# Input normalisation for the first 256 tokens: raw transposes with the row scale applied afterwards, and new ACT, DVE and Pool instruction orders for the prologue

A Trainium2 kernel in Tile, reviewed for correctness before it was run.

## The reference

~~~python
import jax, jax.numpy as jnp
from jax import lax
import numpy as np
D_MODEL = 1024
BATCH = 1
SEQ = 512
DEPTH = 1
CHUNK = 64
ROPE_THETA = 10000.0
RMS_EPS = 1e-6
NEG_INF = -1e30
A_HEADS = 8
A_HEAD_DIM = 64
A_WIDTH = A_HEADS * A_HEAD_DIM
IDX_HEADS = 8
IDX_DIM = 64
IDX_ROPE_DIM = 32
TOPK_MAX = 256
SPARSE_Q_BLOCK = 32
B_HEADS = 8
B_NOPE_DIM = 64
B_ROPE_DIM = 32
B_QK_DIM = B_NOPE_DIM + B_ROPE_DIM
B_V_DIM = 64
B_WIDTH = B_HEADS * B_V_DIM
Q_LORA = 384
KV_LORA = 256
DENSE_Q_BLOCK = 128
D_MIX = A_WIDTH + B_WIDTH
IN_SPLITS = (A_WIDTH, A_WIDTH, A_WIDTH, A_WIDTH, IDX_HEADS * IDX_DIM, IDX_DIM, IDX_HEADS,
             Q_LORA, KV_LORA, B_ROPE_DIM, B_WIDTH)
D_IN = 4 * A_WIDTH + IDX_HEADS * IDX_DIM + IDX_DIM + IDX_HEADS + Q_LORA + KV_LORA + B_ROPE_DIM + B_WIDTH
kernel_name = "hybrid_dsa_mla_parallel_heads"
def rms_norm(x, g):
    xf = x.astype(jnp.float32)
    y = xf * lax.rsqrt(jnp.mean(xf * xf, axis=-1, keepdims=True) + RMS_EPS)
    return (y * g.astype(jnp.float32)).astype(x.dtype)
def rope(x, pos):
    d = x.shape[-1]
    half = d // 2
    freqs = jnp.power(ROPE_THETA, -jnp.arange(half, dtype=jnp.float32) * 2.0 / d)
    ang = pos.astype(jnp.float32)[:, None] * freqs[None, :]
    cos = jnp.cos(ang)[None, :, None, :]
    sin = jnp.sin(ang)[None, :, None, :]
    xf = x.astype(jnp.float32)
    x1, x2 = xf[..., :half], xf[..., half:]
    return jnp.concatenate([x1 * cos - x2 * sin, x2 * cos + x1 * sin], axis=-1).astype(x.dtype)
def chunk_limit(pos):
    return (pos // CHUNK + 1) * CHUNK
def indexer_sparse_attention(q, k, v, q_idx, k_idx, w_idx, pos):
    B, S, H, dh = q.shape
    topk = min(TOPK_MAX, S // 4)
    nblk = S // SPARSE_Q_BLOCK
    key_pos = jnp.arange(S, dtype=jnp.int32)
    idx_scale = (IDX_DIM * IDX_HEADS) ** -0.5
    att_scale = dh ** -0.5
    def to_blocks(a):
        return jnp.moveaxis(a.reshape(B, nblk, SPARSE_Q_BLOCK, *a.shape[2:]), 1, 0)
    def block(args):
        qb, qib, wb, pb = args
        limit = chunk_limit(pb)
        rel = jax.nn.relu(jnp.einsum('bqhd,bsd->bqhs', qib, k_idx).astype(jnp.float32))
        score = jnp.einsum('bqhs,bqh->bqs', rel, wb.astype(jnp.float32)) * idx_scale
        admissible = key_pos[None, :] < limit[:, None]
        score = jnp.where(admissible[None], score, NEG_INF)
        _, sel = lax.top_k(score, topk)
        valid = sel < limit[None, :, None]
        k_sel = jax.vmap(lambda kb, ib: kb[ib])(k, sel)
        v_sel = jax.vmap(lambda vb, ib: vb[ib])(v, sel)
        logits = jnp.einsum('bqhd,bqkhd->bhqk', qb, k_sel).astype(jnp.float32) * att_scale
        logits = jnp.where(valid[:, None], logits, NEG_INF)
        p = jax.nn.softmax(logits, axis=-1).astype(v.dtype)
        return jnp.einsum('bhqk,bqkhd->bqhd', p, v_sel)
    out = lax.map(block, (to_blocks(q), to_blocks(q_idx), to_blocks(w_idx),
                          pos.reshape(nblk, SPARSE_Q_BLOCK)))
    return jnp.moveaxis(out, 0, 1).reshape(B, S, H, dh)
def chunk_causal_attention(q, k, v, pos):
    B, S, H, dq = q.shape
    dv = v.shape[-1]
    nblk = S // DENSE_Q_BLOCK
    scale = dq ** -0.5
    def block(args):
        qb, pb = args
        logits = jnp.einsum('bqhd,bshd->bhqs', qb, k).astype(jnp.float32) * scale
        mask = pos[None, :] < chunk_limit(pb)[:, None]
        logits = jnp.where(mask[None, None], logits, NEG_INF)
        p = jax.nn.softmax(logits, axis=-1).astype(v.dtype)
        return jnp.einsum('bhqs,bshd->bqhd', p, v)
    qbl = jnp.moveaxis(q.reshape(B, nblk, DENSE_Q_BLOCK, H, dq), 1, 0)
    out = lax.map(block, (qbl, pos.reshape(nblk, DENSE_Q_BLOCK)))
    return jnp.moveaxis(out, 0, 1).reshape(B, S, H, dv)
def setup_inputs(seed: int = 0) -> dict:
    key = jax.random.key(seed)
    ks = jax.random.split(key, 12)
    f32 = jnp.float32
    def gain(k, n):
        return 1.0 + 0.02 * jax.random.normal(k, (DEPTH, n), f32)
    x = jax.random.normal(ks[0], (BATCH, SEQ, D_MODEL), f32)
    norm_gain = gain(ks[1], D_MODEL)
    w_in = jax.random.normal(ks[2], (DEPTH, D_MODEL, D_IN), f32) * D_MODEL ** -0.5
    a_q_norm = gain(ks[3], A_HEAD_DIM)
    a_k_norm = gain(ks[4], A_HEAD_DIM)
    b_q_latent_norm = gain(ks[5], Q_LORA)
    b_kv_latent_norm = gain(ks[6], KV_LORA)
    w_uq = jax.random.normal(ks[7], (DEPTH, Q_LORA, B_HEADS * B_QK_DIM), f32) * Q_LORA ** -0.5
    w_ukv = jax.random.normal(ks[8], (DEPTH, KV_LORA, B_HEADS * (B_NOPE_DIM + B_V_DIM)), f32) * KV_LORA ** -0.5
    b_q_norm = gain(ks[9], B_QK_DIM)
    b_k_norm = gain(ks[10], B_QK_DIM)
    w_out = jax.random.normal(ks[11], (DEPTH, D_MIX, D_MODEL), f32) * D_MIX ** -0.5
    return {"x": x, "norm_gain": norm_gain, "w_in": w_in, "a_q_norm": a_q_norm,
            "a_k_norm": a_k_norm, "b_q_latent_norm": b_q_latent_norm,
            "b_kv_latent_norm": b_kv_latent_norm, "w_uq": w_uq, "w_ukv": w_ukv,
            "b_q_norm": b_q_norm, "b_k_norm": b_k_norm, "w_out": w_out}
def reference(x, norm_gain, w_in, a_q_norm, a_k_norm, b_q_latent_norm, b_kv_latent_norm,
              w_uq, w_ukv, b_q_norm, b_k_norm, w_out):
    B, S, _ = x.shape
    pos = jnp.arange(S, dtype=jnp.int32)
    offsets = [int(o) for o in np.cumsum(IN_SPLITS)[:-1]]
    h = x
    for l in range(DEPTH):
        xn = rms_norm(h, norm_gain[l])
        proj = xn @ w_in[l]
        (q_a, k_a, v_a, g_a, q_i, k_i, w_i,
         c_q, c_kv, k_rope, g_b) = jnp.split(proj, offsets, axis=-1)
        q_a = rope(rms_norm(q_a.reshape(B, S, A_HEADS, A_HEAD_DIM), a_q_norm[l]), pos)
        k_a = rope(rms_norm(k_a.reshape(B, S, A_HEADS, A_HEAD_DIM), a_k_norm[l]), pos)
        v_a = v_a.reshape(B, S, A_HEADS, A_HEAD_DIM)
        q_i = q_i.reshape(B, S, IDX_HEADS, IDX_DIM)
        q_i = jnp.concatenate([rope(q_i[..., :IDX_ROPE_DIM], pos), q_i[..., IDX_ROPE_DIM:]], axis=-1)
        k_i = k_i[:, :, None, :]
        k_i = jnp.concatenate([rope(k_i[..., :IDX_ROPE_DIM], pos), k_i[..., IDX_ROPE_DIM:]], axis=-1)[:, :, 0, :]
        o_a = indexer_sparse_attention(q_a, k_a, v_a, q_i, k_i, w_i, pos)
        q_b = (rms_norm(c_q, b_q_latent_norm[l]) @ w_uq[l]).reshape(B, S, B_HEADS, B_QK_DIM)
        kv = (rms_norm(c_kv, b_kv_latent_norm[l]) @ w_ukv[l]).reshape(B, S, B_HEADS, B_NOPE_DIM + B_V_DIM)
        k_nope, v_b = kv[..., :B_NOPE_DIM], kv[..., B_NOPE_DIM:]
        k_rope_h = jnp.broadcast_to(k_rope[:, :, None, :], (B, S, B_HEADS, B_ROPE_DIM))
        k_b = jnp.concatenate([k_nope, k_rope_h], axis=-1)
        q_b = rms_norm(q_b, b_q_norm[l])
        k_b = rms_norm(k_b, b_k_norm[l])
        q_b = jnp.concatenate([q_b[..., :B_NOPE_DIM], rope(q_b[..., B_NOPE_DIM:], pos)], axis=-1)
        k_b = jnp.concatenate([k_b[..., :B_NOPE_DIM], rope(k_b[..., B_NOPE_DIM:], pos)], axis=-1)
        o_b = chunk_causal_attention(q_b, k_b, v_b, pos)
        mixed = jnp.concatenate([o_a.reshape(B, S, A_WIDTH) * jax.nn.silu(g_a),
                                 o_b.reshape(B, S, B_WIDTH) * jax.nn.silu(g_b)], axis=-1)
        h = h + mixed @ w_out[l]
    return h
_drawn_inputs = setup_inputs
def setup_inputs(seed=0):
    import zlib
    import numpy as np
    out = dict(_drawn_inputs(seed))
    spreads = {}
    factors = {'norm_gain': 6.317,
     'a_q_norm': 8.0,
     'a_k_norm': 8.0,
     'b_q_latent_norm': 8.0,
     'b_kv_latent_norm': 8.0,
     'b_q_norm': 8.0,
     'b_k_norm': 8.0}
    for name, (base, spread) in spreads.items():
        noise = np.random.default_rng([zlib.crc32(name.encode()), seed]).standard_normal(out[name].shape)
        drawn = base * np.exp(spread * noise) if base else spread * noise
        out[name] = __import__('jax').numpy.asarray(drawn.astype(out[name].dtype))
    for name, factor in factors.items():
        out[name] = (out[name] * factor).astype(out[name].dtype)
    return out
~~~

## The kernel before

This version passed the check below.

Parts that the change does not touch are left out, as marked.

~~~python
from contextlib import ExitStack
import numpy as np
import concourse.bass as bass
import concourse.tile as tile
from concourse import mybir
from concourse._compat import with_exitstack
F32 = mybir.dt.float32
F32R = mybir.dt.float32r
AF = mybir.ActivationFunctionType
OP = mybir.AluOpType
AX = mybir.AxisListType
S = 512
D = 1024
NT = S // 128
EPS = 1e-6
NEG = -1e30
TOPK = 128
COL = {"q_a": 0, "k_a": 512, "v_a": 1024, "g_a": 1536, "q_i": 2048, "k_i": 2560,
       "c_q": 2632, "c_kv": 3016, "k_rope": 3272, "g_b": 3304}
def constants():
    pos = np.arange(S, dtype=np.float32)
    def table(d):
        half = d // 2
        freqs = np.power(10000.0, -np.arange(half) * 2.0 / d).astype(np.float32)
        ang = (pos[:, None] * freqs[None, :]).astype(np.float64)
        c, s = np.cos(ang), np.sin(ang)
        t = np.stack([np.concatenate([c, c], 1), np.concatenate([-s, s], 1)], 1)
        return t.reshape(NT, 128, 2, d).transpose(1, 2, 0, 3).reshape(128, -1).astype(np.float32)
    q = np.arange(128)
    mask = np.where((q[None, :] // 64) <= (q[:, None] // 64), 0.0, NEG).astype(np.float32)
    wide = np.concatenate([np.zeros((128, 384), np.float32), mask], 1)
    return np.ascontiguousarray(
        np.concatenate([table(64), table(32), np.eye(128, dtype=np.float32), wide], 1))
AHEAD = 8
BANKS = {"mm": 3, "tr": 2, "sc": 2, "pv": 1}
LAG_KI = 7500
LAG_SMALL = 2500
LAG_QI = 3000
LAG_SCALE = 4200
LAG_QA = 6800
LAG_KA = 10500
KEEP_SMALL = 1
KEEP_QI = 5
KEEP_GATE = 9
KEEP_QK = 9
KEEP_LATENT = 9
KEEP_EXP = 4
KEEP_UP = 4
WARM = 11
TK = (2, 5, 5, 13, 12, 6)
I0, I1, I2 = 9, 5, 20
B0, B1, B2, B3, B4 = 9, 84, 23, 11, 7
F0 = 6
A0, A1, OA = 2, 62, 18
W_A = (3, 2, 2)
STEPS_B = [("q", 0, 3), ("t", 1, 2), ("q", 0, 2), ("v", -2, 0), ("p", -1, 0), ("q", 0, 1), ("v", -2, 1),
           ("t", 1, 1), ("q", 0, 0), ("p", -1, 1), ("t", 1, 0), ("p", -1, 2)]
STEPS_A = [("q", 0, 3), ("q", 0, 2), ("v", -2, 0), ("v", -2, 1), ("q", 0, 1), ("p", -1, 1), ("p", -1, 0),
           ("q", 0, 0), ("p", -1, 2)]
DRAIN_B = [("p", 0, 2), ("v", -1, 0), ("p", 0, 0), ("v", -1, 1), ("p", 0, 1), ("v", 0, 0), ("v", 0, 1)]
DRAIN_A = [("v", -1, 0), ("p", 0, 0), ("v", -1, 1), ("p", 0, 1), ("v", 0, 0), ("p", 0, 2), ("v", 0, 1)]
TURN_BANK = ("pv", "tr", "tr")
PT_BANK_B = ("tr", "mm", "tr")
PT_BANK_A = ("mm", "tr", "tr")
Z_POOL_B, Z_POOL_A = (1, 3), (3, 0)
@with_exitstack
def layer(ctx: ExitStack, tc: tile.TileContext, x, norm_gain, w_in, a_q_norm, a_k_norm, b_q_latent,
          b_kv_latent, w_uq, w_ukv, b_q_norm, b_k_norm, w_out, cst, out):
    nc = tc.nc
    P = ctx.enter_context(tc.tile_pool(name="sb", bufs=1))
    PS = ctx.enter_context(tc.tile_pool(name="ps", bufs=1, space=bass.MemoryType.PSUM))
    ctx.enter_context(tc.manual_schedule(engines={mybir.EngineType.PE}))
    E = lambda e: nc.gpsimd if e == "P" else nc.vector
    BUFS = {"tmp": 5, "sml": 12, "b8": 4, "qk8": 4, "V": 2, "gm": 11, "bq": 2, "pt2": 4, "pt1": 4, "wst": 3, "wh": 9,
            "wl": 9, "z0": 2, "z1": 2, "z2": 2, "z3": 2, "m8": 4}
    def sb(tag, shape, dt=F32, name=None):
        return P.tile(list(shape), dt, name=name or tag, tag=tag, bufs=BUFS[tag])
    def tmp(shape=(128, 512)):
        return sb("tmp", shape)
    def small(n):
        return sb("sml", (128, n))
    def psum(tag):
        return PS.tile([128, 512], F32, name=tag, tag=tag, bufs=BANKS[tag])
    def f32(ap):
        return ap.bitcast(F32)
    def rows(ap, n):
        return bass.AP(tensor=ap.tensor, offset=ap.offset, ap=[[0, 128], [1, n]])
    def tok(t):
# ... lines 89 to 97 left out
    def later(ns, fn, served=False):
        waiting.append((clock[0] + ns, len(waiting), fn, served))
    def serve(served=True):
        due = [w for w in waiting if w[0] <= clock[0] and w[3] == served]
# ... lines 102 to 117 left out
    def take(g, n):
        for _ in range(n):
            if next(g, None) is None:
                return
            yield 1
    def weave(*streams):
        live = [[g, n, 0] for g, n in streams]
        while live:
            s = min(live, key=lambda e: e[2] / e[1])
            if next(s[0], None) is None:
                live.remove(s)
            s[2] += 1
            tick()
    def low(g, offset):
        while True:
            with tc.high_priority(offset=-offset):
                if next(g, None) is None:
                    return
            yield 1
# ... lines 137 to 147 left out
    xv = x.rearrange("(t p) d -> p t d", p=128)
    xin = [sb("qk8", (128, 2, D), name=f"xin{i}") for i in range(2)]
    ident = P.tile([128, 128], F32, name="ident")
    grow = sb("z0", (128, 128), name="grow")
    wst = sb("qk8", (128, 8, 104), name="smw")
    wv = w_in.rearrange("(k p) c -> p k c", p=128)
    SWH, SWL = sb("V", (128, 8, 104), F32R, "swh"), sb("V", (128, 8, 104), F32R, "swl")
    for t in range(NT):
        nc.sync.dma_start(xin[t // 2][:, t % 2], xv[:, t])
    for a in range(0, 8, 4):
        ks = slice(a, a + 4)
        nc.sync.dma_start(wst[:, ks, 0:32], wv[:, ks, 3272:3304])
        nc.sync.dma_start(wst[:, ks, 32:104], wv[:, ks, 2560:2632])
    nc.gpsimd.memset(ident, 1.0)
    nc.gpsimd.affine_select(ident, ident, pattern=[[-1, 128]], compare_op=OP.is_equal, fill=0.0, base=0, channel_multiplier=1)
    nhalf = P.tile([128, 8], F32, name="nhalf")
    nc.gpsimd.memset(nhalf, -0.5)
    epsc = P.tile([128, 1], F32, name="epsc")
    nc.gpsimd.memset(epsc, EPS)
    def rsqrt(dst, src):
        return nc.gpsimd.tensor_tensor(dst, src, nhalf[:, :src.shape[-1]], op=OP.pow)
    copies, subs, dsubs, used = [], [], [], [0]
    def after(v, u):
        tc.add_manual_dep(v.ins, u.ins.name, mybir.DependencyInfo(
            mybir.DependencyClass.NoSync, mybir.DependencyReason.DATA), reason="order")
    def chain(*ins):
        for v, u in zip(ins[1:], ins):
            after(v, u)
    zero = sb("pt2", (128, 512), name="zero")
    nc.vector.memset(zero, 0.0)
    warm = psum("tr")
    for _ in range(WARM):
        matmul(warm, zero[:, 0:128].bitcast(F32R), zero.bitcast(F32R), True, True)
    wake = P.tile([128, 1], F32, name="wake")
    wake_ = nc.scalar.activation(wake, epsc, AF.Square)
    for d in (nc.scalar.dma_start(grow[0:8], norm_gain.rearrange("(k p) -> k p", p=128)),
              nc.scalar.dma_start(grow[8:11], b_q_latent.rearrange("(k p) -> k p", p=128)),
              nc.scalar.dma_start(grow[11:13], b_kv_latent.rearrange("(k p) -> k p", p=128))):
        after(d, wake_)
    def first(ins, m):
        for c in copies[used[0] + 1 + m:]:
            after(c, ins)
    plan, where, done = [], {}, []
    IN = {"q_a": 0, "k_a": 512, "v_a": 1024, "g_a": 1536, "q_i": 2048, "g_b": 3304}
    def weight(name, eng="P", high="A"):
        part = None
        if "/" in name:
            name, part = name.split("/")
        if name in IN:
            w, k0, k1, c, n = w_in, 0, 8, IN[name], 512
        elif name == "c_q":
            w, k0, k1, c, n = w_in, 0, 8, 2632, 384
        elif name == "c_kv":
            w, k0, k1, c, n = w_in, 0, 8, 3016, 256
        elif name[:3] == "ukv":
            w, k0, k1, c, n = w_ukv, 0, 2, 512 * int(name[3]), 512
        elif name[:2] == "uq":
            w, k0, k1, c, n = w_uq, 0, 3, 384 * int(name[2]), 384
        else:
# ... lines 207 to 209 left out
        if part:
            a, b = part.split(":")
            ks = ks[int(a):int(b)]
        for i, k in enumerate(ks):
            where[name, k - k0] = len(plan)
            plan.append((w, k, c, n, eng[i % len(eng)], high[i % len(high)]))
    def chunk(w, k, c, n, eng, he):
        st = sb("gm" if len(done) < 8 else "wst", (128, n), name="wst")
# ... lines 218 to 220 left out
        if he == "A":
            copies.append(nc.scalar.copy(h, st))
        else:
            E(he).tensor_copy(h, st)
        i = E(eng).tensor_tensor(l, st, f32(h), op=OP.subtract)
        (subs if eng == "P" else dsubs).append(i)
        return h, l
    def wt(name, i):
        j = where[name, i]
        used[0] = max(used[0], j)
        while len(done) < min(len(plan), j + AHEAD):
            done.append(chunk(*plan[len(done)]))
        return done[j]
    weight("q_i", "PPPD")
# ... lines 235 to 237 left out
        weight(n, "P")
    for n in ("g_a", "q_a", "k_a", "v_a", "ob0", "ob1", "oa0", "oa1", "oz0", "oz1"):
        weight(n, *{'oa1': ('PPPD', 'AD'), 'oz1': ('PPPD',)}.get(n, "P"))
    def tok_jobs(name, nk, lh, ll, n, tiles, use, c=0, mm3=mm3):
        def job(t):
            def step(a, k):
                h, l = wt(name, k)
                mm3(a[:, :n], lh(k)[:, tok(t)], ll(k)[:, tok(t)], h[:, c:c + n], l[:, c:c + n], k == 0, k == nk - 1)
            return nk, step, lambda a: use(t, a)
        return [job(t) for t in tiles]
    def feat_jobs(name, nk, rh, rl, tiles, use):
        def job(c, m):
            def step(a, k):
                h, l = name(k) if callable(name) else wt(name, k)
                mm3(a[:m], h[:, c:c + m], l[:, c:c + m], rh(k), rl(k), k == 0, k == nk - 1)
            return nk, step, lambda a: use((c, m), a)
        return [job(c, m) for c, m in tiles]
    def stream(jobs, group=2, banks=("mm",), skew=True):
        order, start = [], 0
        for i, (nk, _, _) in enumerate(jobs):
            s = start if skew else start - start % nk
            order += [(s + k, i, k) for k in range(nk)]
            start += nk / group if skew in (True, False) else skew
        acc = {}
        for _, i, k in sorted(order):
            nk, step, use = jobs[i]
            if k == 0:
                acc[i] = psum(banks[i % len(banks)])
            step(acc[i], k)
            if k == nk - 1:
                use(acc.pop(i))
            yield 1
    gains = P.tile([128, 13], F32, name="gains")
    XH = [sb("b8", (128, 4, S), F32R, f"xh{i}") for i in range(2)]
    XL = [sb("b8", (128, 4, S), F32R, f"xl{i}") for i in range(2)]
    def xh(k):
        return XH[k // 4][:, k % 4]
    def xl(k):
        return XL[k // 4][:, k % 4]
    SQ, TTR, POW, SCL = {}, {}, {}, {}
    for t in range(NT):
        xt = xin[t // 2][:, t % 2]
        r = small(4)
        sq = tmp(), tmp()
        SQ[t] = nc.scalar.activation(sq[0], xt[:, 0:512], AF.Square, scale=D ** -0.5, accum_out=r[:, 0:1])
        TTR[t] = nc.vector.tensor_tensor_reduce(sq[1], xt[:, 512:], xt[:, 512:], 1.0 / D, EPS, OP.mult, OP.add, r[:, 1:2])
        POW[t] = nc.gpsimd.tensor_tensor(r[:, 2:3], r[:, 0:1], r[:, 1:2], op=OP.add), rsqrt(r[:, 3:4], r[:, 2:3])
        SCL[t] = []
        for xs in (xt[:, 0:512], xt[:, 512:]) if t in (0, 3) else (xt,):
            e = nc.gpsimd if t == 3 else nc.vector
            if t == 3:
                SCL[t].append(e.tensor_scalar(xs, xs, r[:, 3:4], 0.0, op0=OP.mult, op1=OP.add))
            else:
                SCL[t].append(e.tensor_scalar(xs, xs, r[:, 3:4], None, op0=OP.mult))
    xb, XA, XD = {}, {}, {}
    def x_turn(t):
        hf = t // 2
        if t % 2 == 0:
            xb[hf] = [psum(b) for b in (("mm", "mm", "mm", "pv"), ("tr", "tr", "sc", "sc"))[hf]]
        for k in range(8):
            c = (k % 2) * 256 + (t % 2) * 128
            transpose(xb[hf][k // 2][:, c:c + 128], xin[hf][:, t % 2, k * 128:k * 128 + 128], ident)
        parts = lambda k: [xb[hf][k // 2][:, (k % 2) * 256:(k % 2) * 256 + 256]] + [
            f(k)[:, hf * 256:hf * 256 + 256] for f in (xh, xl)]
        for b in range(0, 8 if t % 2 else 0, 2):
            for k in (b, b + 1):
                p, h, l = parts(k)
                XA[hf, k] = nc.scalar.activation(h, p, AF.Copy, scale=gains[:, k:k + 1])
            for k in (b, b + 1):
                p, h, l = parts(k)
                XD[hf, k] = nc.vector.scalar_tensor_tensor(l, p, gains[:, k:k + 1], f32(h), op0=OP.mult, op1=OP.subtract)
    cs32 = P.tile([128, 2, NT, 32], F32, name="cs32")
    wide = P.tile([128, 512], F32, name="wide")
    gb = P.tile([128, 2, 96], F32, name="gb")
    ga = P.tile([128, 2, 64], F32, name="ga")
    def table(dst, raw, g, d):
        h = d // 2
        nc.gpsimd.tensor_tensor(dst[:, 0], raw[:, 0], g[:, None, :].to_broadcast([128, NT, d]), op=OP.mult)
        for a, b in ((0, h), (h, 0)):
            nc.gpsimd.tensor_tensor(dst[:, 1, :, a:a + h], raw[:, 1, :, a:a + h],
                                    g[:, None, b:b + h].to_broadcast([128, NT, h]), op=OP.mult)
    TB = [P.tile([128, 2, NT, 32], F32, name=f"tb{i}") for i in range(2)]
    TA = [P.tile([128, 2, NT, 64], F32, name=f"ta{i}") for i in range(2)]
    gcol = P.tile([128, 3], F32, name="gcol")
    def tables():
        raw = tmp((128, 2, NT, 64))
        nc.sync.dma_start(raw, cst[:, 0:512])
        for i in range(2):
            table(TB[i], cs32, gb[:, i, 64:96], 32)
        nc.gpsimd.memset(gcol[:, 0:1], 1.0)
        nc.gpsimd.tensor_tensor(gcol[0:64, 0:1], gcol[0:64, 1:2], gcol[0:64, 2:3], op=OP.mult)
        for i in range(2):
            table(TA[i], raw, ga[:, i], 64)
    def halves(ap):
        return ap.rearrange("p h (s d) -> p h s d", s=2)
    def rope_mul(m1, m2, src, tab, t, heads, d):
        h = d // 2
        nc.vector.tensor_tensor(
            halves(m2), halves(src)[:, :, ::-1, :],
            tab[:, 1, t].rearrange("p (s d) -> p s d", s=2)[:, None].to_broadcast([128, heads, 2, h]), op=OP.mult)
        nc.vector.tensor_tensor(m1, src, tab[:, 0, t][:, None, :].to_broadcast([128, heads, d]), op=OP.mult)
    def split(h, l, p):
        return nc.scalar.copy(h, p), nc.vector.tensor_tensor(l, p, f32(h), op=OP.subtract)
    sm = P.tile([128, NT, 104], F32, name="sm")
    KIH = sb("z3", (128, S), F32R, "kih")
    KIL = sb("z3", (128, S), F32R, "kil")
    QSUM = []
    def use_small(_, a):
        st = tmp()
        first(nc.scalar.copy(st[:104], a[:104]), KEEP_SMALL)
        def turn():
            p = psum("tr")
            for t in range(NT):
                transpose(p[:, t * 104:t * 104 + 104], st[:104, tok(t)], ident[:104, :104])
            nc.scalar.copy(sm.rearrange("p t c -> p (t c)"), p[:, :416])
            p3 = p[:, :416].rearrange("p (t c) -> p t c", t=NT)
            kid = tmp((128, NT, 128))
            k4 = kid.rearrange("p t (u d) -> p t u d", u=2)
            m = tmp((128, NT, 32))
            for u in range(2):
                nc.scalar.copy(k4[:, :, u, 32:64], p3[:, :, 64:96])
            src = p3[:, :, 32:64]
            nc.vector.tensor_tensor(halves(m), halves(src)[:, :, ::-1, :], halves(cs32[:, 1]), op=OP.mult)
            nc.vector.tensor_tensor(src, src, cs32[:, 0], op=OP.mult)
            for u in range(2):
                nc.vector.tensor_tensor(k4[:, :, u, 0:32], src, m, op=OP.add)
            nc.scalar.activation(sm[:, :, 96:104], sm[:, :, 96:104], AF.Copy, scale=512 ** -0.5)
            def turn2():
                p = psum("tr")
                for t in range(NT):
                    transpose(p[:, tok(t)], kid[:, t], ident)
                kil = split(KIH, KIL, p)[1]
                if len(QSUM) == 3:
                    after(kil, QSUM[2])
            later(LAG_KI, turn2)
        later(LAG_SMALL, turn)
    dve = [None]
    cq, ckv, cqs, ckvs = [], [], [], []
    def latent(a, gcol, hl, sqs, tag):
        h = sb(tag, (128, S), F32R, "lath")
        l = sb(tag, (128, S), F32R, "latl")
        sq = tmp()
        g = gains[:, gcol + len(hl):gcol + len(hl) + 1]
        e = nc.scalar.activation(h, a, AF.Copy, scale=g)
        first(e, KEEP_LATENT)
        after(nc.scalar.activation(sq, a, AF.Square), e)
        dve[0] = nc.vector.scalar_tensor_tensor(l, a, g, f32(h), op0=OP.mult, op1=OP.subtract).ins
        if sqs:
            nc.gpsimd.tensor_tensor(sqs[0], sqs[0], sq, op=OP.add)
        else:
            sqs.append(sq)
        hl.append((h, l))
    def lat_q(_, a):
        latent(a, 8, cq, cqs, "gm")
    def lat_kv(_, a):
        latent(a, 11, ckv, ckvs, "pt2")
    x_turn(0)
    gp = psum("sc")
    transpose(gp[:, :13], grow[:13], ident[:13, :13])
    gains_ = nc.scalar.copy(gains, gp[:, :13])
    x_turn(1)
    x_turn(2)
    sm_acc = psum("mm")
    def small_step(hf, k):
        c = slice(hf * 256, hf * 256 + 256)
        matmul(sm_acc[:104, c], SWH[:, k], xh(k)[:, c], hf == 0 and k == 0, False)
        matmul(sm_acc[:104, c], SWH[:, k], xl(k)[:, c], False, False)
    SWA, SWD = [], []
    for a in range(0, 8, 4):
        ks = slice(a, a + 4)
        SWA.append((nc.gpsimd.tensor_copy if a else nc.scalar.copy)(SWH[:, ks], wst[:, ks]))
    for k in range(4):
        small_step(0, k)
    x_turn(3)
    for k in range(4, 8):
        small_step(0, k)
    for a in range(0, 8, 4):
        ks = slice(a, a + 4)
        SWD.append(nc.vector.tensor_tensor(SWL[:, ks], wst[:, ks], f32(SWH[:, ks]), op=OP.subtract))
    qi_ = stream(tok_jobs("q_i", 8, xh, xl, 512, [1, 2, 3], lambda t, a: use_qi(t, a), mm3=mm3w), 3, ("mm", "mm", "pv"), 1.99)
    for i, ks in enumerate(((0,), (1,), (2, 3), (4, 5), (6, 7))):
        for k in ks:
            small_step(1, k)
        run(take(qi_, i // 2 + 1))
        if i == 0:
            xa, xd = [[f[hf, k] for hf in range(2) for k in range(8)] for f in (XA, XD)]
            chain(wake_, SQ[0], SQ[1], SQ[2], gains_, *xa[:2], SQ[3], SWA[0], *xa[2:8], copies[0],
                  *xa[8:10], copies[1], *xa[10:12], copies[2], *xa[12:], copies[3], copies[4])
            chain(TTR[0], TTR[1], *SCL[0], *SCL[1], TTR[2], TTR[3], xd[0], *SCL[2], *xd[1:], dsubs[0], *SWD)
            chain(*POW[0], *POW[1], *POW[2], *POW[3], *SCL[3], SWA[1], *subs[:3])
        if i == 2:
            nc.sync.dma_start(cs32, cst[:, 512:768])
    for k in range(8):
        matmul(sm_acc[:104], SWL[:, k], xh(k), False, k == 7)
    nc.sync.dma_start(wide, cst[:, 896:1408])
    for i, (b, a) in enumerate(((b_q_norm, a_q_norm), (b_k_norm, a_k_norm))):
        nc.sync.dma_start(gcol[0:64, 1 + i:2 + i], b[0:64].rearrange("(p o) -> p o", o=1))
        nc.sync.dma_start(gb[:, i], rows(b, 96))
        nc.sync.dma_start(ga[:, i], rows(a, 64))
    use_small(None, sm_acc)
    HALF = slice(0, 64), slice(64, 128)
    QI = [sb("qk8", (128, 4, 384), F32R, f"qi{u}") for u in range(2)]
    def use_qi(t, a):
        q = tmp()
        q3 = q.rearrange("p (h d) -> p h d", h=8)
        m = tmp((128, 8, 32))
        a3 = a.rearrange("p (h d) -> p h d", h=8)
        first(nc.scalar.copy(q3[:, :, 32:64], a3[:, :, 32:64]), KEEP_QI)
        rope_mul(a3[:, :, 0:32], m, a3[:, :, 0:32], cs32, t, 8, 32)
        QSUM.append(nc.vector.tensor_tensor(q3[:, :, 0:32], a3[:, :, 0:32], m, op=OP.add))
        def turn():
            p = psum("tr" if t == 1 else "sc")
            for h in range(4):
                transpose(p[:, tok(h)], q[:, tok(h)], ident)
            p3 = p.rearrange("p (h c) -> p h c", h=4)
            for u in range(2):
                nc.scalar.copy(QI[u][HALF[u], :, tok(t - 1)], p3[HALF[u]])
            for u in range(2):
                a, b = QI[u][HALF[u], :, tok(t - 1)], QI[u][HALF[1 - u], :, tok(t - 1)]
                nc.vector.tensor_tensor(b, p3[HALF[u]], f32(a), op=OP.subtract)
        later(LAG_QI, turn)
    run(qi_)
    with tc.issue_after(subs[-1].ins):
        tables()
    masks = {0: wide[:, 384:512]}
    ACC = {t: P.tile([128, (t + 1) * 128], F32, name=f"acc{t}") for t in (1, 2, 3)}
    def index():
        for t in (3, 2, 1):
            n = (t + 1) * 128
            acc = masks[t] = ACC[t]
            for h in range(8):
                u = h % 2
                p = psum(("sc", "tr")[h % 2])
                matmul(p[:, :n], QI[u][:, h // 2, tok(t - 1)], KIH[:, :n], True, False)
                matmul(p[:, :n], QI[u][:, h // 2, tok(t - 1)], KIL[:, :n], False, True)
# ... lines 473 to 475 left out
                if h == 0:
                    nc.vector.scalar_tensor_tensor(acc, r[:, :n], w, wide[:, 512 - n:], op0=OP.mult, op1=OP.add)
                else:
                    dve[0] = nc.vector.scalar_tensor_tensor(acc, r[:, :n], w, acc, op0=OP.mult, op1=OP.add).ins
                yield 1
    MR, MR_KEY = [], 40
    def topk():
        for _ in range(TOPK // 8):
            for t in (3, 2, 1):
                with tc.issue_after(dve[0]):
                    m = sb("m8", (128, 8))
                    nc.vector.max(m, masks[t])
                    MR.append(nc.vector.match_replace(masks[t], m, masks[t], -3e38))
                    dve[0] = MR[-1].ins
                yield 1
# ... lines 491 to 499 left out
    rl = P.tile([128, 8], F32, name="rl")
    rlx = P.tile([128, 16], F32, name="rlx")
    kr = P.tile([128, NT, 32], F32, name="kr")
    kb = P.tile([128, NT], F32, name="kb")
    t8 = P.tile([128, 16], F32, name="t8")
    def latent_scales():
        for i, (s, n) in ((1, (ckvs[0], 256)), (0, (cqs[0], 384))):
            p = psum("tr")
            for t in range(NT):
                transpose(p[:, tok(t)], s[:, tok(t)], ident)
            c = slice(8 + 4 * i, 12 + 4 * i)
            if i:
                nc.vector.tensor_reduce(t8[:, c], p.rearrange("p (t c) -> p t c", t=NT), axis=AX.X, op=OP.add)
            else:
                m = tmp()
                for t in range(NT):
                    nc.scalar.activation(m[:, tok(t)], p[:, tok(t)], AF.Copy, accum_out=t8[:, 8 + t:9 + t])
            nc.vector.tensor_scalar(t8[:, 4 * i:4 * i + 4], t8[:, c], 1.0 / n, EPS, op0=OP.mult, op1=OP.add)
        rsqrt(rl, t8[:, 0:8])
        nc.scalar.activation(rlx[:, 0:4], rl[:, 0:4], AF.Copy, scale=96 ** -0.5)
        nc.scalar.activation(rlx[:, 8:12], rl[:, 4:8], AF.Copy, scale=0.5)
        nc.scalar.activation(rlx[:, 12:16], rl[:, 0:4], AF.Copy, scale=-(96 ** -0.5))
    weave((lq, 24 - I2), (take(tk, TK[0]), TK[0]))
    gA, gB = [], []
    def gate_jobs(name, res):
        def use(_, a):
            g = sb("gm", (128, S), name="gate")
            first(nc.scalar.activation(g, a, AF.Tanh, scale=0.5), KEEP_GATE)
            dve[0] = nc.vector.scalar_tensor_tensor(g, g, 1.0, a, op0=OP.add, op1=OP.mult).ins
            res.append(g)
        return feat_jobs(name, 8, xh, xl, [(i * 128, 128) for i in range(4)], use)
    gb_ = stream(gate_jobs("g_b", gB), 4, ("pv", "mm", "mm", "mm"), 0.35)
    later(LAG_SCALE, latent_scales)
    weave((take(gb_, 8), 8), (take(tk, TK[1]), TK[1]))
    settle()
    sq = tmp((128, 2, NT, 32))
    ssr = small(4)
    src = sm[:, :, 0:32]
    nc.scalar.activation(sq[:, 0], src, AF.Square)
    nc.vector.tensor_reduce(ssr, sq[:, 0], axis=AX.X, op=OP.add)
    nc.vector.tensor_scalar(kb, ssr, 1.0 / 96, EPS, op0=OP.mult, op1=OP.add)
    nc.vector.tensor_tensor(kr, src, TB[1][:, 0], op=OP.mult)
    nc.vector.tensor_tensor(halves(sq[:, 1]), halves(src)[:, :, ::-1, :], halves(TB[1][:, 1]), op=OP.mult)
    nc.vector.tensor_tensor(kr, kr, sq[:, 1], op=OP.add)
    nc.gpsimd.tensor_tensor(rlx[:, 4:8], t8[:, 4:8], rl[:, 4:8], op=OP.mult)
    nc.gpsimd.tensor_tensor(kb, kb, t8[:, 4:8], op=OP.mult)
    nc.gpsimd.tensor_tensor(kr, kr, rlx[:, 4:8][:, :, None].to_broadcast([128, NT, 32]), op=OP.mult)
    KST, VB, QST = {}, {}, {}
    nqb = P.tile([128, NT, 8], F32, name="nqb")
    def up_kv(hf):
        K = KST[hf] = sb("qk8", (128, NT, 4, 96), name="kst")
        V = VB[hf] = sb("V", (128, NT, 4, 128), F32R, "vb")
        def use(t, a):
            a3 = a.rearrange("p (h d) -> p h d", h=4)
            sq = tmp((128, 4, 64))
            r = small(8)
            first(nc.scalar.activation(sq, a3[:, :, 0:64], AF.Square, scale=96 ** -0.5), KEEP_UP)
            first(nc.scalar.activation(V[:, t, :, 0:64], a3[:, :, 64:128], AF.Copy, scale=rlx[:, 8 + t:9 + t]), KEEP_UP)
            nc.vector.tensor_reduce(r[:, 0:4], sq, axis=AX.X, op=OP.add)
            nc.scalar.activation(r[:, 0:4], r[:, 0:4], AF.Identity, bias=kb[:, t:t + 1])
            nc.vector.scalar_tensor_tensor(V[:, t, :, 64:128], a3[:, :, 64:128], rlx[:, 8 + t:9 + t],
                                           f32(V[:, t, :, 0:64]), op0=OP.mult, op1=OP.subtract)
            rsqrt(r[:, 4:8], r[:, 0:4])
            nc.gpsimd.tensor_tensor(K[:, t, :, 64:96], kr[:, t][:, None, :].to_broadcast([128, 4, 32]),
                                    r[:, 4:8][:, :, None].to_broadcast([128, 4, 32]), op=OP.mult)
            nc.vector.tensor_tensor(K[:, t, :, 0:64], a3[:, :, 0:64],
                                    r[:, 4:8][:, :, None].to_broadcast([128, 4, 64]), op=OP.mult)
        yield from stream(tok_jobs(f"ukv{hf}", 2, lambda k: ckv[k][0], lambda k: ckv[k][1], 512, range(NT), use), 1, ("sc", "tr"))
    def up_q(hf):
        Q = QST[hf] = sb("qk8", (128, NT, 4, 96), name="qst")
        def use(t, a):
            a3 = a[:, :384].rearrange("p (h d) -> p h d", h=4)
            sq = tmp((128, 4, 96))
            r = small(8)
            m = tmp((128, 4, 32))
            first(nc.scalar.activation(sq, a3, AF.Square, scale=rlx[:, t:t + 1]), KEEP_UP)
            first(nc.scalar.copy(Q[:, t, :, 0:64], a3[:, :, 0:64]), KEEP_UP)
            rope_mul(Q[:, t, :, 64:96], m, a3[:, :, 64:96], TB[0], t, 4, 32)
            nc.vector.tensor_reduce(r[:, 0:4], sq, axis=AX.X, op=OP.add)
            nc.scalar.activation(r[:, 0:4], r[:, 0:4], AF.Identity, bias=epsc)
            rsqrt(r[:, 4:8], r[:, 0:4])
            nc.scalar.activation(nqb[:, t, hf * 4:hf * 4 + 4], r[:, 4:8], AF.Copy, scale=rlx[:, 12 + t:13 + t])
            nc.gpsimd.tensor_tensor(Q[:, t, :, 64:96], Q[:, t, :, 64:96], m, op=OP.add)
        yield from stream(tok_jobs(f"uq{hf}", 3, lambda k: cq[k][0], lambda k: cq[k][1], 384, range(NT), use), 1, ("sc", "tr"))
    def up(hf):
        yield from up_kv(hf)
        yield from up_q(hf)
    weave((up(0), 20), (take(gb_, 12), 12), (take(tk, TK[2]), TK[2]))
    weave((up(1), 20), (gb_, 12), (take(tk, TK[3]), TK[3]))
    PTB = [[(0, 0), (0, 1), (0, 2), (0, 3)], [(1, 1), (1, 2), (1, 3), (3, 3)], [(2, 2), (2, 3)]]
    def attention(heads, turn, score, mask, nq, V, gate, finish):
        Z, PT, OV, R = {}, {}, {}, {}
        SP, END, ZM = {}, {}, {}
        def qk(h, t):
            n = (t + 1) * 128
            sc = psum("sc")
            score(h, t, sc[:, :n], n)
            z = Z[h, t] = sb(f"z{t}", (128, n))
            if t % 2:
                R[h] = small(6)
            r, i = R[h], t % 2
            m = nc.vector.tensor_tensor_reduce(z, sc[:, :n], mask(t), nq(h, t), 3e38, OP.add, OP.min, r[:, i:i + 1])
            dve[0], ZM[h, t] = m.ins, m
            e = nc.scalar.activation(z, z, AF.Exp, bias=r[:, i:i + 1], scale=-1.0, accum_out=r[:, 2 + i:3 + i])
            if not turn:
                first(e, KEEP_EXP)
            if not turn and h == 1 and t >= 2:
                after(e, END[0][1])
                if t == 2:
                    after(m, END[0][0])
                    after(ZM[h, 3], m)
            elif not turn and h > 1 and t == 3:
                after(m, SP[h - 2, 0][1])
                if h == 7:
                    for v, u in zip((m, e), END[6]):
                        after(v, u)
            elif not turn and h == 6 and t in (1, 2):
                after(m, SP[h - 2, 2][1] if t == 2 else OV[h - 2, 1])
            if not turn and h and t == 0:
# ... lines 619 to 628 left out
            for u in (t + 1, t):
                z, w = Z[h, u], r[:, 4 + u % 2:5 + u % 2]
                if u in (Z_POOL_B if turn else Z_POOL_A):
                    nc.gpsimd.tensor_scalar(z, z, w, 0.0, op0=OP.mult, op1=OP.add)
                else:
                    END[h].append(nc.scalar.activation(z, z, AF.Copy, scale=w))
        def pt(h, b):
            p = psum((PT_BANK_B if turn else PT_BANK_A)[b])
            n = len(PTB[b]) * 128
            for i, (j, t) in enumerate(PTB[b]):
                transpose(p[:, tok(i)], Z[h, t][:, tok(j)], ident)
            tag = "pt2" if n == 512 else "pt1"
            ph, pl = sb(tag, (128, n), F32R, "ph"), sb(tag, (128, n), F32R, "pl")
# ... lines 642 to 654 left out
        def pv(h, part):
# ... lines 656 to 665 left out
            if h % 2 == 0:
                OV["ov"] = tmp()
            ov = OV["ov"]
            d, s = (slice(0, 64), slice(64, 128)) if h % 2 == 0 else (slice(64, 128), slice(0, 64))
            nc.scalar.copy(ov[d], o[s])
            OV[h, 1] = nc.vector.tensor_tensor(ov[d], o[d], ov[d], op=OP.add)
            if h % 2:
                eng = nc.vector if not turn and h == n - 1 else (nc.vector if turn else nc.gpsimd)
                eng.tensor_tensor(ov, ov, gate(h // 2), op=OP.mult)
                mh, ml = finish(h // 2)
                nc.scalar.copy(mh, ov)
                (nc.vector if h == 5 else eng).tensor_tensor(ml, ov, f32(mh), op=OP.subtract)
        a, n = heads[0], heads[-1] + 1
        fns = dict(q=qk, t=turn, v=pv, p=pt)
# ... lines 680 to 691 left out
    BT, A, KSP = {}, {}, {}
    KL = P.tile([128, 4, S], F32R, name="kl")
    def turn_b(h, w):
        src, ts = (KST, range(NT)) if w == 2 else (QST, (2 * w, 2 * w + 1))
        n = len(ts) * 128
        p = psum(TURN_BANK[w])
        for i, t in enumerate(ts):
            transpose(p[:96, tok(i)], src[h // 4][:, t, h % 4], ident)
        if w == 2:
            assert not A.get("k_a")
            hl = KL.rearrange("p g c -> p (g c)")[:96, h % 2 * 1024:h % 2 * 1024 + 1024].rearrange("p (u c) -> p u c", u=2)
        else:
# ... lines 704 to 706 left out
        else:
            nc.scalar.activation(hl[:, 0], p[:96, :n], AF.Copy, scale=gcol[:96, 0:1])
            nc.vector.scalar_tensor_tensor(hl[:, 1], p[:96, :n], gcol[:96, 0:1], f32(hl[:, 0]), op0=OP.mult, op1=OP.subtract)
        BT[h, w] = hl[:, 0], hl[:, 1]
    def score_b(h, t, o, n):
        (qh, ql), (kh, kl) = BT[h, t // 2], BT[h, 2]
        mm3(o, qh[:, tok(t % 2)], ql[:, tok(t % 2)], kh[:, :n], kl[:, :n], True, True)
    MB, ADD = {}, {}
# ... lines 715 to 722 left out
    DUP = lambda b, a, e=nc.sync: e.dma_start(f32(b), f32(a))
    nqa = P.tile([128, NT, 8], F32, name="nqa")
    def proj(name, tab):
        def use(t, a):
            q, m = tmp((128, 8, 64)), tmp((128, 8, 64))
            r = small(16)
            a3 = a.rearrange("p (h d) -> p h d", h=8)
# ... lines 730 to 765 left out
    VA, VLOW = {}, []
# ... lines 767 to 788 left out
    MAH = sb("b8", (128, 4, S), F32R, "mah")
    MAL = sb("b8", (128, 4, S), F32R, "mal")
    QZ = [sb("tmp", (128, S), F32R, "qz") for _ in range(2)]
# ... lines 792 to 805 left out
    OB = [sb("b8", (128, NT, 512), name="ob") for _ in range(2)]
# ... lines 807 to 837 left out
_INS = ["x", "norm_gain", "w_in", "a_q_norm", "a_k_norm", "b_q_latent_norm", "b_kv_latent_norm", "w_uq", "w_ukv",
        "b_q_norm", "b_k_norm", "w_out"]
def kernel(**inputs):
# ... lines 841 to 844 left out
    for name in _INS:
        a = np.ascontiguousarray(inputs[name])[0]
        arrays[f"in_{name}"] = a
        args.append(nc.dram_tensor(f"in_{name}", a.shape, mybir.dt.from_np(a.dtype), kind="ExternalInput").ap())
    c = constants()
    arrays["cst"] = c
    args.append(nc.dram_tensor("cst", c.shape, mybir.dt.from_np(c.dtype), kind="ExternalInput").ap())
    args.append(nc.dram_tensor("out", (S, D), F32, kind="ExternalOutput").ap())
# ... lines 853 to 857 left out
~~~

## The change

The first two token tiles no longer wait for their RMS scale before TensorE transposes them. They are transposed raw, the two per-token scales are broadcast through TensorE into the spare columns of the gains bank, and one VectorE pass applies gain and scale together. ScalarE then makes the high part and GpSimd the low part, while tiles 2 and 3 keep the old path. The explicit chains are rewritten so that this work comes ahead of the statistics of the later tiles, and the warm-up is shortened because real PE work starts sooner.

~~~diff
--- before.py
+++ after.py
@@ -45,9 +45,11 @@
 KEEP_QK = 9
 KEEP_LATENT = 9
 KEEP_EXP = 4
 KEEP_UP = 4
-WARM = 11
+WARM = 7
+XLE = "PPPP"
+XSC = {2: "DD", 3: "PP"}
 TK = (2, 5, 5, 13, 12, 6)
 I0, I1, I2 = 9, 5, 20
 B0, B1, B2, B3, B4 = 9, 84, 23, 11, 7
 F0 = 6
@@ -273,24 +275,26 @@
     def xh(k):
         return XH[k // 4][:, k % 4]
     def xl(k):
         return XL[k // 4][:, k % 4]
-    SQ, TTR, POW, SCL = {}, {}, {}, {}
+    SQ, TTR, POW, SCL, RS = {}, {}, {}, {}, {}
     for t in range(NT):
         xt = xin[t // 2][:, t % 2]
-        r = small(4)
+        r = RS[t] = small(4)
         sq = tmp(), tmp()
         SQ[t] = nc.scalar.activation(sq[0], xt[:, 0:512], AF.Square, scale=D ** -0.5, accum_out=r[:, 0:1])
         TTR[t] = nc.vector.tensor_tensor_reduce(sq[1], xt[:, 512:], xt[:, 512:], 1.0 / D, EPS, OP.mult, OP.add, r[:, 1:2])
         POW[t] = nc.gpsimd.tensor_tensor(r[:, 2:3], r[:, 0:1], r[:, 1:2], op=OP.add), rsqrt(r[:, 3:4], r[:, 2:3])
         SCL[t] = []
-        for xs in (xt[:, 0:512], xt[:, 512:]) if t in (0, 3) else (xt,):
-            e = nc.gpsimd if t == 3 else nc.vector
-            if t == 3:
-                SCL[t].append(e.tensor_scalar(xs, xs, r[:, 3:4], 0.0, op0=OP.mult, op1=OP.add))
+        for i, e in enumerate(XSC.get(t, "")):
+            xs = xt[:, i * 512:i * 512 + 512]
+            if e == "A":
+                SCL[t].append((e, nc.scalar.activation(xs, xs, AF.Copy, scale=r[:, 3:4])))
+            elif e == "P":
+                SCL[t].append((e, nc.gpsimd.tensor_scalar(xs, xs, r[:, 3:4], 0.0, op0=OP.mult, op1=OP.add)))
             else:
-                SCL[t].append(e.tensor_scalar(xs, xs, r[:, 3:4], None, op0=OP.mult))
-    xb, XA, XD = {}, {}, {}
+                SCL[t].append((e, nc.vector.tensor_scalar(xs, xs, r[:, 3:4], None, op0=OP.mult)))
+    xb, XA, XD, XN, XR = {}, {}, {}, {}, {}
     def x_turn(t):
         hf = t // 2
         if t % 2 == 0:
             xb[hf] = [psum(b) for b in (("mm", "mm", "mm", "pv"), ("tr", "tr", "sc", "sc"))[hf]]
@@ -298,15 +302,28 @@
             c = (k % 2) * 256 + (t % 2) * 128
             transpose(xb[hf][k // 2][:, c:c + 128], xin[hf][:, t % 2, k * 128:k * 128 + 128], ident)
         parts = lambda k: [xb[hf][k // 2][:, (k % 2) * 256:(k % 2) * 256 + 256]] + [
             f(k)[:, hf * 256:hf * 256 + 256] for f in (xh, xl)]
-        for b in range(0, 8 if t % 2 else 0, 2):
+        for b in range(0, 8 if t == 3 else 0, 2):
             for k in (b, b + 1):
                 p, h, l = parts(k)
                 XA[hf, k] = nc.scalar.activation(h, p, AF.Copy, scale=gains[:, k:k + 1])
             for k in (b, b + 1):
                 p, h, l = parts(k)
                 XD[hf, k] = nc.vector.scalar_tensor_tensor(l, p, gains[:, k:k + 1], f32(h), op0=OP.mult, op1=OP.subtract)
+    def x_scale(p):
+        for t in range(2):
+            transpose(p[:, 256 + t * 128:384 + t * 128], RS[t][:, 3:4].to_broadcast([128, 128]), ident)
+        rb = tmp((128, 256))
+        XR[0] = nc.scalar.copy(rb, p[:, 256:512])
+        xn = xin[0].rearrange("p t (k c) -> p (t k) c", c=256)
+        for b in range(0, 8, 2):
+            for k in (b, b + 1):
+                XN[k] = nc.vector.scalar_tensor_tensor(
+                    xn[:, k], xb[0][k // 2][:, (k % 2) * 256:(k % 2) * 256 + 256], gains[:, k:k + 1], rb, op0=OP.mult, op1=OP.mult)
+            h, l = [f[b // 4][:, b % 4:b % 4 + 2, 0:256] for f in (XH, XL)]
+            XA[0, b] = nc.scalar.copy(h, xn[:, b:b + 2])
+            XD[0, b] = E(XLE[b // 2]).tensor_tensor(l, xn[:, b:b + 2], f32(h), op=OP.subtract)
     cs32 = P.tile([128, 2, NT, 32], F32, name="cs32")
     wide = P.tile([128, 512], F32, name="wide")
     gb = P.tile([128, 2, 96], F32, name="gb")
     ga = P.tile([128, 2, 64], F32, name="ga")
@@ -391,12 +408,13 @@
         latent(a, 8, cq, cqs, "gm")
     def lat_kv(_, a):
         latent(a, 11, ckv, ckvs, "pt2")
     x_turn(0)
+    x_turn(1)
     gp = psum("sc")
     transpose(gp[:, :13], grow[:13], ident[:13, :13])
     gains_ = nc.scalar.copy(gains, gp[:, :13])
-    x_turn(1)
+    x_scale(gp)
     x_turn(2)
     sm_acc = psum("mm")
     def small_step(hf, k):
         c = slice(hf * 256, hf * 256 + 256)
@@ -419,13 +437,15 @@
         for k in ks:
             small_step(1, k)
         run(take(qi_, i // 2 + 1))
         if i == 0:
-            xa, xd = [[f[hf, k] for hf in range(2) for k in range(8)] for f in (XA, XD)]
-            chain(wake_, SQ[0], SQ[1], SQ[2], gains_, *xa[:2], SQ[3], SWA[0], *xa[2:8], copies[0],
-                  *xa[8:10], copies[1], *xa[10:12], copies[2], *xa[12:], copies[3], copies[4])
-            chain(TTR[0], TTR[1], *SCL[0], *SCL[1], TTR[2], TTR[3], xd[0], *SCL[2], *xd[1:], dsubs[0], *SWD)
-            chain(*POW[0], *POW[1], *POW[2], *POW[3], *SCL[3], SWA[1], *subs[:3])
+            xa, xd = [XA[1, k] for k in range(8)], [XD[1, k] for k in range(8)]
+            hx = [XA[0, k] for k in range(0, 8, 2)]
+            xl_ = {e: [XD[0, b] for b in range(0, 8, 2) if XLE[b // 2] == e] for e in "DP"}
+            sc = {e: [[x for f, x in SCL[t] if f == e] for t in range(NT)] for e in "ADP"}
+            chain(wake_, SQ[0], SQ[1], gains_, XR[0], SQ[2], hx[0], SQ[3], *sc["A"][2], hx[1], SWA[0], *sc["A"][3], hx[2], hx[3], copies[0], *xa[:2], copies[1], *xa[2:4], copies[2], *xa[4:], copies[3], copies[4])
+            chain(TTR[0], TTR[1], XN[0], XN[1], TTR[2], XN[2], TTR[3], *sc["D"][2], XN[3], XN[4], XN[5], *sc["D"][3], XN[6], XN[7], *xl_["D"], *xd, dsubs[0], *SWD)
+            chain(*POW[0], *POW[1], *POW[2], xl_["P"][0], *POW[3], *sc["P"][2], *sc["P"][3], SWA[1], *xl_["P"][1:], *subs[:3])
         if i == 2:
             nc.sync.dma_start(cs32, cst[:, 512:768])
     for k in range(8):
         matmul(sm_acc[:104], SWL[:, k], xh(k), False, k == 7)
~~~

## The check

The check is the build for the chip, then a run in the instruction-level simulator with its race detector on. The run must end, and the outputs must be finite and agree with the reference within bounds. The ways it can end:

A. it passes
B. a data race: two accesses to the same memory (SBUF, PSUM or DRAM) that nothing orders, a PSUM bank conflict among them
C. a semaphore race: a wait that different increments can meet, or an increment or clear that is not ordered with a wait and can change what the wait sees
D. deadlock or hang: instructions wait on each other for ever, whether the build finds the cycle, the simulator stops, or the run times out
E. NaN or inf turns up in an output or on the way
F. wrong values: finite, but they differ from the reference by more than the check allows
G. a read of memory that was never written or still holds another tile's data, or an access out of bounds
H. the build refuses the kernel: no space, an operand or instruction that the hardware rules do not allow, or a check of the builder such as low-precision accumulation
I. the chip stops the program with an error

## The review, before the run

**Least trusted: the `tmp` ring against the new chains.** `rb = tmp((128, 256))` shares tag `tmp` (5 slots) with the square scratch of the statistics loop.

That loop runs for all four tiles before `x_scale` is traced. The first writes of the tag in code order are therefore SQ0, TTR0, SQ1, TTR1, SQ2, TTR2, SQ3, TTR3, and ninth XR[0], which writes `rb`. Tile hands out slots at the first write and keeps that order within a tag, so XR[0] may be placed only after SQ[2], TTR[2], SQ[3] and TTR[3].

The chains demand the opposite:
- ACT: `SQ[1], gains_, XR[0], SQ[2], hx[0], SQ[3]` puts SQ[2] and SQ[3] after XR[0].
- DVE: `TTR[1], XN[0], XN[1], TTR[2], XN[2], TTR[3]` puts TTR[2] after XN[0], and XN[0] reads `rb`.

The shortest cycle is XR[0] → SQ[2] by the chain and SQ[2] → XR[0] by tag order. Five slots do not help, because the conflict is over order and not over count. The old chains had no such conflict: their `tmp` writers were only the SQ/TTR pairs, in code order on each engine. A private tile or another tag for `rb` would remove the cycle. If slots could be taken out of order, XR[0] would find a free one and this suspicion would fall.

**Chains without the tag order.** POW[2] needs SQ[2] and TTR[2]. `xl_["P"][0]` needs hx[0], which needs XN[0] and XN[1]. POW[3] needs SQ[3] and TTR[3]. The tile-2 scales need POW[2]. hx[1] needs XN[3], which follows those scales. SWA[0] follows hx[1]. On PE, `small_step(0, 2)` needs `xl_["P"][1]`, which follows the tile-3 scales and SWA[1]; neither of those needs `x_turn(3)`. No cycle was found here.

**PSUM.**
- `gp` now holds gains in columns 0–12 and the scales in 256–511. PE writes the second range after ACT reads the first, in one bank; Tile serialises same-bank accesses within a tile.
- `sc` has two slots for `gp`, `xb[1][2]` and `xb[1][3]`. The third waits for gains_ and XR[0], and neither depends on `x_turn(2)`.
- `mm` has three slots held by `xb[0]`. `sm_acc` takes the first one back after XN[0] and XN[1]. `pv` comes back after XN[7].

**Reuse of `xin[0]`.** XN overwrites the raw input. Its readers are SQ, TTR and the transposes of `x_turn(0)` and `x_turn(1)`, all traced earlier. XN also depends on `rb`, whose transposes follow those in PE order.

**Layouts.** `"p t (k c) -> p (t k) c"` gives eight contiguous 256-column blocks. Each bank half `(k % 2) * 256` holds tokens 0–255 of feature block k. The `XH` and `XL` slices are [128, 2, 256], matching `xn[:, b:b + 2]`.

**Broadcast.** `RS[t][:, 3:4].to_broadcast([128, 128])` transposed puts r[token] in every partition, which is what a feature-major multiply needs. Column 3 is written by `rsqrt`, and all 256 columns that XR[0] reads are written. The zero-step PE operand is new and carries a small build risk.

**Numerics.** The value is now (x·gain)·r instead of (x·r)·gain, an fp32 rounding difference. The low part is still the fp32 value minus the rounded high part. A top-k near-tie could flip, but no more readily than before.

**Engine rules.** VectorE reads one PSUM tensor. GpSimd reads and writes SBUF only. GpSimd writing an F32R low part is already done by `subs`.

**b8 tag.** First writes are XH0 (hx[0]), XL0 (`xl_["P"][0]`), XH1 (hx[2]), XL1 (`xl_["P"][2]`). The chains agree with that order, unlike `tmp`.

**Warm-up.** `WARM = 7` affects timing only.

Chances: A 0.35, B 0.02, C 0.01, D 0.53, E 0.01, F 0.03, G 0.01, H 0.04, I 0.00.

Forecast: D

## The result

The version deadlocked.

~~~text
DeadlockException: Deadlock detected!
Tile wst_358 (needed by I-359, InstDMACopy from kernel.py::220) is waiting for a slot of tag 'wst' (without tag= or offset=, a tile's tag is its name) of pool 'sb' (bufs=3); all of that tag's slots are held by wst_304, wst_321, wst_338.
If the tiles on a line above must be live at the same time, raise bufs= for their tag or give some of them another tag.
  line 873, in kernel: with tile.TileContext(nc, schedule_with_timeline_sim=True) as tc:
~~~

## The repair

A later version passed the same check. Against the failing version:

~~~diff
--- before.py
+++ after.py
@@ -307,19 +307,19 @@
             for k in (b, b + 1):
                 p, h, l = parts(k)
                 XA[hf, k] = nc.scalar.activation(h, p, AF.Copy, scale=gains[:, k:k + 1])
             for k in (b, b + 1):
                 p, h, l = parts(k)
                 XD[hf, k] = nc.vector.scalar_tensor_tensor(l, p, gains[:, k:k + 1], f32(h), op0=OP.mult, op1=OP.subtract)
     def x_scale(p):
         for t in range(2):
             transpose(p[:, 256 + t * 128:384 + t * 128], RS[t][:, 3:4].to_broadcast([128, 128]), ident)
-        rb = tmp((128, 256))
+        rb = sb("pt1", (128, 256), name="rb")
         XR[0] = nc.scalar.copy(rb, p[:, 256:512])
         xn = xin[0].rearrange("p t (k c) -> p (t k) c", c=256)
         for b in range(0, 8, 2):
             for k in (b, b + 1):
                 XN[k] = nc.vector.scalar_tensor_tensor(
                     xn[:, k], xb[0][k // 2][:, (k % 2) * 256:(k % 2) * 256 + 256], gains[:, k:k + 1], rb, op0=OP.mult, op1=OP.mult)
             h, l = [f[b // 4][:, b % 4:b % 4 + 2, 0:256] for f in (XH, XL)]
             XA[0, b] = nc.scalar.copy(h, xn[:, b:b + 2])
             XD[0, b] = E(XLE[b // 2]).tensor_tensor(l, xn[:, b:b + 2], f32(h), op=OP.subtract)
~~~

## Why

**The fault.** `rb = tmp((128, 256))` in `x_scale` draws from tag `tmp`. The rewritten `chain(...)` calls then ask for an order that this tag cannot give.

**Tag order.** The statistics loop `for t in range(NT)` is written before `x_scale(gp)`. Each trip does `sq = tmp(), tmp()`, with `SQ[t]` writing the first tile and `TTR[t]` the second. In code order the first writes of `tmp` are therefore SQ[0], TTR[0], SQ[1], TTR[1], SQ[2], TTR[2], SQ[3], TTR[3], and then XR[0], which writes `rb`. Tile gives slots at first write and keeps that order within a tag. XR[0] must therefore come after SQ[2], TTR[2], SQ[3] and TTR[3].

**Chain order.** The ACT chain reads `gains_, XR[0], SQ[2], hx[0], SQ[3]`, so SQ[2] comes after XR[0]. The DVE chain reads `TTR[1], XN[0], XN[1], TTR[2]`, and XN[0] reads `rb`, so TTR[2] comes after XR[0] too. SQ[2] is earlier in code and is held by the chain. XR[0] is later in code and is held by tag order. Neither can go first.

**Why not the count.** `tmp` has five slots. The four squares of tiles 0 and 1 have no later reader, so their slots come free. The tag is blocked by order, which fits with the message not listing it.

**How the message follows.** With XR[0] stuck, XN, the `hx` copies and everything behind them on ACT are stuck, including `copies[0]`, which follows `hx[3]`. Loads of weights run on ahead. `chunk` stages the first eight in tag `gm` and later ones in `wst`, which has three slots. With nothing consumed, the holders wst_304, wst_321 and wst_338 would be the chunks at positions 8, 9 and 10 of `plan`, and the waiter wst_358 the one at position 11. In code order the holders come before the waiter, and they wait for their own copies and subtractions. `copies[8]` and later are not in the printed chain. In `use_small`, `first(nc.scalar.copy(st[:104], a[:104]), KEEP_SMALL)` holds those traced so far: `used[0]` is 4 there, so `copies[6:]` are put after a copy that reads `sm_acc`, and `sm_acc` needs the stuck `xh`.

So `wst` is a symptom, and the tool's advice to raise `bufs=` for it would leave the cycle between XR[0] and SQ[2] in place (not run).

**The repair.** The only changed line is `rb = sb("pt1", (128, 256), name="rb")`, and that version passed. In the printed code, the other writers of `pt1` are the `ph` and `pl` tiles of `pt`, in attention, far later. `rb` is thus first in its tag and owes nothing to SQ or TTR. This is a cure: the order edge is gone, the chains stay as they were, and `pt1` already has four buffers and holds 256-column tiles.

`WARM`, `XLE`, `XSC`, the raw transposes, the broadcast of `RS[t]` and the in-place write to `xin[0]` are the same in the passing version, so none of them causes the fault alone.

**Not settled.** No run isolates which of the two conflicts, SQ[2] or TTR[2], bound first. Each is enough. Moving SQ[2] and SQ[3] ahead of XR[0] in the ACT chain, and TTR[2] and TTR[3] ahead of XN[0] in the DVE chain, should also remove the cycle, at the cost of the intended order (not run).

## On a chip

The build stopped, so no program reached a chip and nothing was computed wrongly. The data flow has no cycle, since XR[0] reads only `gp`, which is filled from the scales of tiles 0 and 1, and SQ[2] reads only the raw input; the conflict exists between Tile's slot order and the added order edges. This rests on the code and the tool message.

## The review in hindsight

The review was right in letter and cause. The deciding step was listing the first writes of `tmp` in code order, with `rb` as the ninth, and setting that list beside the chain text `gains_, XR[0], SQ[2], hx[0], SQ[3]`. It also saw that "the conflict is over order and not over count", and that "a private tile or another tag for `rb` would remove the cycle", which is what the repair does.

One real flaw is the weight left on passing. The review stated the in-order rule for a tag as given, worked out a closed two-step cycle from it, and then allowed "If slots could be taken out of order" and put 0.35 on A. Under the rule it had just stated, that escape was closed.

It also did not follow the stall downstream to the weight staging. Doing so would have shown that the report was likely to name `wst` rather than `tmp`: `copies[0]` stands behind `hx[3]` in the ACT chain, while the weight loads run on ahead.

## What to carry to other kernels

When explicit order edges move an instruction ahead of earlier-written ones, list the first writes of every tag it touches in code order and check that the new edges never ask for the reverse. Free slots do not help when the conflict is over order. A deadlock report may name a tag that is only starved downstream, so trace back from the holders to the first instruction that cannot start before raising any `bufs=`.
